# A change to a kernel

A Trainium2 kernel in raw Bass. Each change is traced through the code before it is run; then its result is given, and at the end why.

## The inputs

From the reference program:

~~~python
D_MODEL = 1024
BATCH = 1
SEQ = 256
DEPTH = 2
N_EVEN = (DEPTH + 1) // 2
N_ODD = DEPTH // 2
D_FF = 2816
N_MOD = 9
EPS = 1e-6
ATT_HEADS = 4
ATT_QK_DIM = 64
ATT_V_DIM = 2 * ATT_QK_DIM
QK_COLS = ATT_HEADS * 2 * ATT_QK_DIM
ATT_WIDTH = ATT_HEADS * ATT_V_DIM
Q_BLOCK = 128
POOL_WINDOWS = (2, 4, 8, 16)
POOL_GROUPS = len(POOL_WINDOWS)
POOL_WIDTH = D_MODEL // 2
POOL_GROUP_DIM = POOL_WIDTH // POOL_GROUPS
AB_IN_WIDTH = 2 * QK_COLS + ATT_WIDTH + POOL_WIDTH
MIX_WIDTH = ATT_WIDTH + POOL_WIDTH
CONV_WIDTH = D_MODEL
CONV_K = 3
DEPTH_2 = 1
ROPE_THETA = 500000.0
NORM_EPS = 1e-6
MLA_HEADS = 8
MLA_NOPE = 64
MLA_ROPE = 32
MLA_V = 64
KV_LORA = 4 * MLA_V
Q_LORA = 3 * KV_LORA
ATTN_Q_BLOCK = 128
MOBA_HEADS = 8
MOBA_HD = 64
MOBA_ROT = MOBA_HD // 4
MOBA_BLOCK = 256
MOBA_TOPK = 3
MOBA_Q_CHUNK = 32
N_GROUPS = 4
EXPERTS_PER_GROUP = 8
N_EXPERTS = N_GROUPS * EXPERTS_PER_GROUP
EXPERT_TOPK = 2
EXPERT_FF = 256
EXPERT_BLOCK = 256
IN_WIDTH = sum(IN_SPLITS)
def setup_inputs(seed=0):
    out = dict(first_inputs(seed))
    for name, value in second_inputs(seed + 1).items():
        if name != "x":
            out[name + "_2"] = value
    return out
def setup_inputs(seed=0):
    import zlib
    import numpy as np
    out = dict(_drawn_inputs(seed))
    spreads = {}
    factors = {'qk_norm_g': 3.026,
     'lambda_q1': 8.0,
     'attn_norm_2': 8.0,
     'q_norm_2': 8.0,
     'kv_norm_2': 8.0,
     'ffn_norm_2': 4.344,
     'b_router_group_2': 7.728,
     'b_router_expert_2': 8.0,
     'final_norm_2': 2.805}
    for name, (base, spread) in spreads.items():
        noise = np.random.default_rng([zlib.crc32(name.encode()), seed]).standard_normal(out[name].shape)
        drawn = base * np.exp(spread * noise) if base else spread * noise
        out[name] = jnp.asarray(drawn.astype(out[name].dtype))
    for name, factor in factors.items():
        out[name] = (out[name] * factor).astype(out[name].dtype)
    return out
~~~

## The kernel

This version passes the check below. Parts that the changes do not touch are left out, as marked.

~~~python
from contextlib import ExitStack
import numpy as np
import concourse.bass as bass
from concourse import mybir
F32 = mybir.dt.float32
F32R = mybir.dt.float32r
ALU = mybir.AluOpType
ACT = mybir.ActivationFunctionType
AX_X = mybir.AxisListType.X
P = 128
T = 256
D = 1024
KT = D // P
F = 2816
CH = 256
NCH = F // CH
# ... lines 17 to 19 left out
NMOD = 9
# ... lines 21 to 23 left out
UW = 2048
# ... lines 25 to 31 left out
C_GA, C_GB = C_QB + 1536, C_QB + 1536 + D
STAGES = [
    ("ffn0", NCH), ("mix0", 12), ("ffn1", NCH), ("ffn2", NCH), ("mix1", 16), ("ffn3", NCH),
    ("blk2", 32), ("moe", NE),
]
CHUNKED = ("ffn0", "ffn1", "ffn2", "ffn3", "moe")
KR_UNIT, UQ_UNITS = 4, (12, 13, 14, 15)
def unit_width(stage, u):
    if stage == "blk2" and u == KR_UNIT:
        return KT * MLA_Q
    if stage == "blk2" and u in UQ_UNITS:
        return (QL // P) * 2 * MLA_Q
    return UW
def slot_plan():
    first, widths, chunks, n = {}, [[], [], []], {}, 0
    for stage, units in STAGES:
        first[stage] = [len(w) for w in widths]
        chunks[stage] = n
        if stage in CHUNKED:
# ... lines 51 to 53 left out
        else:
            for u in range(units):
                widths[u % 3].append(unit_width(stage, u))
    return first, widths, chunks
def constants():
    parts, at = [], {}
    def put(name, a):
        a = np.asarray(a, np.float32)
        full = np.zeros((P, a.shape[1]), np.float32)
        full[: a.shape[0]] = a
        at[name] = (sum(x.shape[1] for x in parts), a.shape[1])
        parts.append(full)
# ... lines 66 to 81 left out
    def rope(rot):
        half = rot // 2
        freq = np.power(np.float32(500000.0), -np.arange(half, dtype=np.float32) / np.float32(half)).astype(np.float32)
# ... lines 85 to 113 left out
def build(nc, a, const_dram, out):
# ... lines 115 to 118 left out
    with ctx:
# ... lines 120 to 126 left out
        def sem(name):
            if name not in sem_of:
                sem_of[name] = ctx.enter_context(nc.semaphore(name))
            return sem_of[name]
# ... lines 131 to 133 left out
        ada_raw = sb("ada_raw", [P, 2, UW])
# ... lines 135 to 154 left out
        bada = sb("bada", [P, 2 * NMOD * KT])
        modv = sb("modv", [P, 2 * NMOD * KT])
        ada_sum = sb("ada_sum", [P, D])
# ... lines 158 to 172 left out
        def mod(layer, v, k=None):
            o = (layer * NMOD + v) * KT
            return modv[:, o:o + KT] if k is None else modv[:, o + k:o + k + 1]
# ... lines 176 to 196 left out
        htok_hi = sb_over("htok_hi", "arena", 0, [P, 2, D])
# ... lines 198 to 204 left out
        htok_lo = sb_over("htok_lo", "arena", 4096, [P, 2, D])
        pickT = sb_over("pickT", "exps", 0, [P, NG + 1, T])
        raw_odd = [ada_raw[:, 0, :], ada_raw[:, 1, :], ar(6144, 2048)]
        silu2 = act_tile[:, 0:2 * T].rearrange("p (i n) -> p i n", i=2)
        hid2 = act_tile[:, 2 * T:4 * T].rearrange("p (i n) -> p i n", i=2)
        y_hi = sb_over("y_hi", "hf", 0, [P, D])
        y_lo = sb_over("y_lo", "hf", D, [P, D])
        gates = ada_raw[:, :, :].rearrange("p g (k t) -> p g k t", k=KT)
# ... lines 213 to 216 left out
        high = [sem(f"high{s}") for s in range(3)]
        split = [sem(f"split{s}") for s in range(3)]
# ... lines 219 to 224 stand in the diff
                self.eng, self.n = eng, {}
            def __call__(self, name, k=1):
                self.n[name] = self.n.get(name, 0) + k
                self.eng.wait_ge(sem(name), self.n[name])
        def experts_of(eng, g, step, ends):
# ... lines 230 to 232 left out
            with eng.Fori(0, (tail - head) // 2) as i:
                for half in range(2):
                    step(i * 2 + (e0 + head + half), (head + half) % 2, None)
# ... lines 236 to 238 left out
            return raw_odd[s] if parity else raw[s][:, :]
        BESIDE = {0: (0,), 1: (1,), 2: (2, 3)}
# ... lines 241 to 246 stand in the diff
        def kxn(w, c0, n):
            return w[:, c0:c0 + n].rearrange("(k p) n -> p k n", p=P)
        def dyn(w, c, n=CH):
            return w[:, bass.ds(c * n, n)].rearrange("(k p) n -> p k n", p=P)
        def unit_source(stage, u):
            if stage == "mix0":
                if u < 8:
                    return kxn(a["w_in_ab"][0], (0, 256, 512, 768, 1536, 1792, 1024, 1280)[u], 256)
                return kxn(a["w_out_ab"][0], (u - 8) * 256, 256)
            if stage == "mix1":
                if u < 12:
                    return kxn(a["w_in_c"][0], (D, 2 * D, 0)[u % 3] + (u // 3) * 256, 256)
                return kxn(a["w_out_c"][0], (u - 12) * 256, 256)
            w = a["w_in_2"][0]
            if u < 4:
                return kxn(w, u * 256, 256)
            if u == KR_UNIT:
                return kxn(w, C_KR - MLA_NOPE, MLA_Q)
            if u < 11:
                return kxn(w, C_QB + (u - 5) * 256, 256)
            if u == 11:
                return kxn(a["w_ukv_2"][0], 0, D)
            if u < 16:
                return kxn(a["w_uq_2"][0], (u - 12) * 2 * MLA_Q, 2 * MLA_Q)
            if u < 24:
                return kxn(w, C_GA + (u - 16) * 256, 256)
            if u < 28:
                return kxn(a[("w_o_mla_2", "w_o_moba_2")[u % 2]][0], ((u - 24) // 2) * 512, 512)
            return kxn(a["w_out_2"][0], (u - 28) * 256, 256)
        @block.sync
        def _(sp):
            nsmall = [0]
            def small(dst, src, name="small_landed"):
                sp.dma_start(dst, src).then_inc(sem(name), 16)
            small(xin, a["x"][0].rearrange("(t p) d -> p t d", p=P), "x_landed")
            small(cst[:, :], const_dram[:, 0:late_at], "const_landed")
            sp.wait_ge(sem("rows_cleared"), 1)
            def rows(name, src, cols=slice(0, P)):
                o, n = ROWS[name]
                small(vrows[o:o + n, cols], src, "rows_landed")
# ... lines 287 to 296 left out
            for half in range(2):
                rows("qk_g", a["qk_norm_g"][0], slice(64 * half, 64 * half + 64))
            o, _ = ROWS["lam"]
# ... lines 300 to 313 stand in the diff
                    load_last = last_down.pop()
                    load_last()
                if not isinstance(n, int) or n > 0:
                    sp.wait_ge(split[s], n)
                k = src.shape[1]
                sp.dma_start(raw[s][:, 0:width].rearrange("p (k n) -> p k n", k=k), src).then_inc(landed[s], 16)
# ... lines 320 to 363 stand in the diff
            for g in range(NG):
                small(wrout[:, :, NG + EG * g:NG + EG * g + EG],
# ... lines 366 to 388 stand in the diff
                src_e = e if src_e is None else src_e
                for s, w in enumerate((a["w_exp_gate_2"], a["w_exp_up_2"], a["w_exp_down_2"])):
                    w = w[0, src_e] if isinstance(src_e, int) else w[0, bass.ds(src_e, 1)].rearrange("e k n -> (e k) n")
                    w = w.rearrange("(k p) n -> p k n", p=P)
                    if isinstance(e, int) and e == 0:
                        load(s, b_moe[s], w)
                        continue
                    if not isinstance(e, int) or e > 1:
                        sp.wait_ge(split[s], e + (b_moe[s] - 1))
                    sp.dma_start(weights_of(s, parity).rearrange("p (k n) -> p k n", k=w.shape[1]),
                                 w).then_inc((landed_odd if parity else landed)[s], 16)
            expert(0, 0)
            sp.wait_ge(sem("mixed"), 2)
            small(late, const_dram[:, late_at:], "late_landed")
            expert(1, 1)
            with sp.Fori(0, (NE - 2) // 2) as i:
                for half in range(2):
                    expert(i * 2 + 2 + half, half)
            sp.wait_ge(sem("overflow_known"), 1)
            has_fifth = sp.value_load(overflow[0:1, 0:1], min_val=0, max_val=1)
            base = sp.value_load(overflow[0:1, 1:2], min_val=0, max_val=NE - EG)
            with sp.If(has_fifth > 0):
                with sp.Fori(0, EG // 2) as i:
                    for half in range(2):
                        expert(i * 2 + NE + half, half, base + (i * 2 + half))
            for t in range(2):
                sp.wait_ge(sem("out_ready"), t + 1)
                sp.dma_start(out[0, t * P:(t + 1) * P, :], xout[:, t, :]).then_inc(sem("out_stored"), 16)
            sp.wait_ge(sem("out_stored"), 32)
        @block.gpsimd
        def _(pool):
            wait = Tally(pool)
            n = [0]
            def link(ins):
# ... lines 423 to 429 stand in the diff
                    ins.then_inc(sem("pool_self"), 1)
                    pool.wait_ge(sem("pool_self"), i * 7 + (n_self + done[0]))
# ... lines 432 to 438 stand in the diff
                        if r == 0:
                            ins = pool.tensor_tensor(ada_sum[:, :], w[:, 0, :], w[:, 1, :], ALU.add)
                        else:
                            step(pool.tensor_tensor(w[:, 0, :], w[:, 0, :], w[:, 1, :], ALU.add), i)
# ... lines 443 to 457 stand in the diff
                h = w // 2
                link(pool.tensor_tensor(dst[:, g:4, 16:PADT], src[:, g:4, 16:PADT], src[:, g:4, 16 - h:PADT - h], ALU.add))
# ... lines 460 to 467 left out
                if g == 0:
# ... lines 469 to 475 stand in the diff
            freed = {}
# ... lines 477 to 530 left out
            def linear(stage, u, freed_by=None, xh=hhi, xl=hlo, ready=None, b=None):
                s, b = u % 3, u % 2 if b is None else b
# ... lines 533 to 537 left out
            def token_major(stage, u, freed_by):
# ... lines 539 to 578 left out
            def ada_columns(v):
                pe.wait_ge(ada_used[1], v * 2 + 2)
                if isinstance(v, int) and v > 0 or not isinstance(v, int):
                    pe.wait_ge(sem("mod_ready"), v)
                for k in range(KT):
                    mm = pe.matmul(ps[:, 6, k:k + 1], ada_sum[:, k * P:(k + 1) * P], ones[:, 0:1], start=True, stop=True)
                mm.then_inc(sem("ada_columns_ready"), 1)
                if isinstance(v, int):
                    freed[6] = (sem("mod_ready"), v + 1)
            pe.wait_ge(sem("lam_exp"), 1)
# ... lines 589 to 595 stand in the diff
                    if not (isinstance(c, int) and c + ch == 0):
                        pe.wait_ge(sem("silu_done"), c + ch)
                    halves(0, ps[:, 0, :])
                def up(c):
                    pe.wait_ge(split[1], c + b0[1] + 1)
                    if not (isinstance(c, int) and c + ch == 0):
# ... lines 602 to 611 left out
                def down(c, parity, last=False):
                    if last:
                        wait("last_split")
                    else:
                        pe.wait_ge(split[2], c + b0[2] + 1)
                    pe.wait_ge(sem("hid_split"), c + ch + 1)
                    wh = whi[2][:, :].rearrange("p (k n) -> p k n", k=2)
                    wl = wlo[2][:, :].rearrange("p (k n) -> p k n", k=2)
                    for m in range(KT):
                        if last and m == 4:
                            pe.wait_ge(split[2], c + b0[2] + 1)
                        o = ps[:, 2 + m // 2, (m % 2) * T:(m % 2 + 1) * T]
                        for k in range(2):
                            mm = three(o, wh[:, k, m * P:(m + 1) * P], wl[:, k, m * P:(m + 1) * P],
                                       hidhi[parity][:, k, :], hidlo[parity][:, k, :], False, last and k == 1, shared=True)
                        if last and m in (1, 3, 5):
                            mm.then_inc(sem("out_pair"), 1)
                        if m == 3 and not last:
                            mm.then_inc(sem("down_half"), 1)
                    mm.then_inc(used[2], 1)
# ... lines 632 to 640 left out
                def pair(i, v=None):
                    for half in range(2):
                        c = i * 2 + half
                        gate(c + 1)
                        up(c + 1)
                        down(c, half)
# ... lines 647 to 660 stand in the diff
                    up(c + 1)
                    down(c, c % 2)
                    c += 1
                down(c, c % 2, last=True)
# ... lines 665 to 671 stand in the diff
            def qk_sums(i):
                wait("sq_done")
# ... lines 674 to 693 left out
            def diff_scores(h):
                for half in range(2):
                    rows = slice(64 * half, 64 * half + 64)
                    scores(2 * h + half, q0[rows, h, :], k0[rows, h, :])
            norm_sums()
            first_units(("sq_done", "sq_done"))
            for u in range(8):
                if 1 < u < 6:
                    linear("mix0", u, "sq_done" if u < 4 else "pool_in_ready")
                elif u < 2:
# ... lines 704 to 711 stand in the diff
                    wait("qk_ready", 4)
                    diff_scores(0)
# ... lines 714 to 745 left out
            def output_part(s, b, k, xh, xl, last=False):
                for m in range(2):
                    c = slice(k * 2 * P + m * P, k * 2 * P + (m + 1) * P)
                    mm = three(ps[:, b, m * T:(m + 1) * T], whi[s][:, c], wlo[s][:, c], xh[:, k, :], xl[:, k, :],
                               False, last, shared=True)
                if last:
# ... lines 752 to 764 left out
            for s, b in ((2, 0), (0, 1)):
                for k in range(4):
                    if b == 0 and k % 2 == 0:
                        wait("mix_split")
                    output_part(s, b, k, mhi, mlo, last=(k == 3))
                frees(b, "x_ready")
            for u in (10, 11):
                linear("mix0", u, "x_ready", mhi, mlo)
            def outputs(stage, u0, ready=None):
# ... lines 774 to 783 stand in the diff
                linear("mix1", u, ("evacuated", "v_done", "y_done")[u % 3])
            outputs("mix1", 12, lambda k: wait("mix_split") if k % 2 == 0 else None)
            norm_sums()
            chunked("ffn3")
            norm_sums()
            def rope(r):
# ... lines 790 to 794 left out
                elif r < 5:
                    src = q0[:, 2 * (r - 1):2 * r, :] if r < 3 else k0[:, 2 * (r - 3):2 * (r - 2), :]
                    mm = pe.matmul(ps[:, b, :], c_("swap_moba"), src, start=True, stop=True)
# ... lines 798 to 910 left out
            for half in range(2):
                wait("mixed_split")
                for u in (28, 29):
                    for k in range(4 * half, 4 * half + 4):
                        output_part(u % 3, 2 + u % 2, k, hhi, hlo, last=(k == KT - 1))
                    if half:
# ... lines 917 to 956 left out
            def into_hidden(s, e, p, g):
                pe.wait_ge(split[s], e + (b_moe[s] + 1))
                if s == 0 and (not isinstance(e, int) or e >= 2):
                    pe.wait_ge(sem("moe_hidden"), e - 1)
                hi, lo = block_h(g)
                o = ps[:, p, s * CH:(s + 1) * CH]
                for k in range(KT):
                    if isinstance(e, int) and e == 0 and s == 0:
                        wait("gathered_split")
                    c = slice(k * CH, (k + 1) * CH)
# ... lines 967 to 970 left out
            def hidden_turn(e, p):
                pe.wait_ge(sem("moe_hidden"), e + 1)
                if not isinstance(e, int) or e >= 1:
# ... lines 974 to 977 left out
            def out_of_hidden(e, p, g, j):
# ... lines 979 to 982 left out
                for n in range(2):
                    for k in range(2):
                        hi, lo = (x[p][:, 0, k * P:(k + 1) * P] for x in (hidhi, hidlo))
                        c = slice(k * D + n * 512, k * D + (n + 1) * 512)
# ... lines 987 to 991 left out
            def scatter(g, pairs=range(4)):
                pe.wait_ge(sem("y_split"), g + 1)
                for pr in pairs:
# ... lines 995 to 1060 left out
        def _(act):
            wait = Tally(act)
            turn = [0, 0, 0]
            def split_high(s, n, width=UW, after_use=True):
                act.wait_ge(landed[s], (n + 1) * 16)
                if not isinstance(n, int) or n > 0:
# ... lines 1067 to 1075 left out
            def norm(slots=()):
# ... lines 1077 to 1085 left out
                roots(D, T)
# ... lines 1087 to 1089 left out
            def norm_high(shift):
                for k in range(KT):
                    wait("t_ready")
                    if shift is None:
# ... lines 1094 to 1107 left out
            def chunked(stage):
                b0, ch, count = first[stage], chunk0[stage], NCH
                def gate(c):
                    act.wait_ge(used[0], c + b0[0] + 1)
                    if not (isinstance(c, int) and c + ch == 0):
                        act.wait_ge(sem("hid_done"), c + ch)
                    act.activation(silu[:, :], ps[:, 0, :], ACT.Silu).then_inc(sem("silu_done"), 1)
                def high_hidden(c, parity):
                    act.wait_ge(sem("hid_done"), c + ch + 1)
                    if not (isinstance(c, int) and c < 2):
                        act.wait_ge(used[2], c + b0[2] - 1)
                    act.activation(hidhi[parity][:, :, :], hid[:, :].rearrange("p (k t) -> p k t", k=2), ACT.Copy).then_inc(sem("hid_high"), 1)
                def last_halves():
                    n = b0[2] + count - 1
                    act.wait_ge(landed[2], (n + 1) * 16)
                    act.wait_ge(sem("down_half"), ch + count - 1 - CHUNKED.index(stage))
                    act.activation(columns(whi[2], 0), columns(raw[2], 0), ACT.Copy).then_inc(sem("last_high"), 1)
                    act.wait_ge(used[2], n)
                    act.activation(columns(whi[2], 1), columns(raw[2], 1), ACT.Copy).then_inc(high[2], 1)
                def chunk(c, parity, down=True, last=False):
                    if down:
                        gate(c)
                    split_high(0, c + b0[0] + 1)
                    if not down:
                        gate(c)
                    high_hidden(c, parity)
                    split_high(1, c + b0[1] + 1)
                    if last:
                        last_halves()
                    elif down:
                        split_high(2, c + b0[2])
                chunk(0, 0, down=False)
                with act.Fori(0, (count - 2) // 2) as i:
                    for half in range(2):
                        chunk(i * 2 + 1 + half, (1 + half) % 2)
                for c in range((count - 2) // 2 * 2 + 1, count):
                    chunk(c, c % 2, last=(c == count - 1))
                for s in range(3):
                    turn[s] = b0[s] + count + (s < 2)
# ... lines 1147 to 1150 left out
            def pair(b, rows=P):
                return ps[0:rows, b, :].rearrange("p (n t) -> p n t", n=2)
# ... lines 1153 to 1161 left out
            def o_out(j):
                wait("o_ready")
                copy(hf[:, 2 * j:2 * j + 2, :], pair(6)).then_inc(sem("o_copied"), 1)
                act.activation(sq[:, j, :], ps[:, 6, :], ACT.Square).then_inc(sem("o_read"), 1)
            for u in range(8):
# ... lines 1167 to 1171 left out
                if u < 4:
                    dst = (q0 if u < 2 else k0)[:, 2 * (u % 2):2 * (u % 2) + 2, :]
                    copy(dst, pair(b)).then_inc(sem("qk_copied"), 1)
                    act.activation(sq[:, u % 2, :], ps[:, b, :], ACT.Square).then_inc(sem("sq_done"), 1)
                elif u < 6:
                    copy(pool_in[:, 2 * (u - 4):2 * (u - 4) + 2, 16:PADT], pair(b)).then_inc(sem("pool_in_ready"), 1)
                else:
                    copy(v0[:, :, 256 * (u - 6):256 * (u - 5)], pair(b)).then_inc(sem("v_ready"), 1)
# ... lines 1180 to 1211 left out
            chunked("ffn1")
# ... lines 1213 to 1215 left out
            chunked("ffn2")
# ... lines 1217 to 1234 left out
            chunked("ffn3")
# ... lines 1236 to 1242 left out
            for u in range(11):
                s, b = u % 3, u % 2
                act.wait_ge(used[s], first["blk2"][s] + u // 3 + 1)
                if u < 4:
                    if u >= 2:
                        wait("sums_done")
                    copy(hf[:, 2 * u:2 * u + 2, :], pair(b)).then_inc(sem("latent_copied"), 1)
                    act.activation(sq[:, u % 2, :], ps[:, b, :], ACT.Square).then_inc(sem("sq_done"), 1)
                elif u == KR_UNIT:
                    copy(krope[64:96, :], ps[64:96, b, 0:T]).then_inc(sem("rope_in"), 1)
                elif u < 9:
                    j = u - 5
                    dst = (q0 if j < 2 else k0)[:, 2 * (j % 2):2 * (j % 2) + 2, :]
                    copy(dst, pair(b), MOBA_HD ** -0.5 if j < 2 else 1.0).then_inc(sem("rope_in"), 1)
                else:
                    copy(v0[:, :, 256 * (u - 9):256 * (u - 8)], pair(b)).then_inc(sem("v_ready"), 1)
# ... lines 1259 to 1269 left out
            for j in range(4):
                ins = copy(kA[0:64, 2 * j:2 * j + 2, :], pair(2 + j, 64))
# ... lines 1272 to 1275 left out
            for u in UQ_UNITS:
# ... lines 1277 to 1279 left out
                copy(qA[0:MLA_Q, 2 * i:2 * i + 2, :], pair(b, MLA_Q), MLA_Q ** -0.5).then_inc(sem("rope_in"), 1)
# ... lines 1281 to 1283 left out
            for i in range(17):
                if i + 2 < 16:
                    exps_of(i + 2)
                if i % 2:
# ... lines 1288 to 1290 left out
                    copy(gates[:, g // 4, 2 * (g % 4):2 * (g % 4) + 2, :], pair(u % 2)).then_inc(sem("evacuated"), 1)
# ... lines 1292 to 1331 left out
            def expert_silu(e, p):
                act.wait_ge(used[1], e + (b_moe[1] + 1))
                if not isinstance(e, int) or e >= 2:
                    act.wait_ge(sem("moe_hidden"), e - 1)
                act.activation(silu2[:, p, :], ps[:, p, 0:CH], ACT.Silu).then_inc(sem("moe_silu"), 1)
            def hidden_high(e, p):
                act.wait_ge(sem("moe_turned"), e + 1)
                if not isinstance(e, int) or e >= 2:
# ... lines 1340 to 1384 left out
        def _(dve):
# ... lines 1386 to 1419 left out
            def ada_mod(v):
                dve.wait_ge(sem("ada_columns_ready"), v + 1)
                sl = bass.ds(v * KT, KT) if not isinstance(v, int) else slice(v * KT, (v + 1) * KT)
                dve.tensor_tensor(modv[:, sl], ps[:, 6, 0:KT], bada[:, sl], ALU.add).then_inc(sem("mod_ready"), 1)
# ... lines 1424 to 1426 left out
            def ada_here(v):
                if v:
                    dve.wait_ge(sem("ada_columns_ready"), v)
                for r in range(4):
                    dve.wait_ge(ada_landed[r % 2], (2 * v + r // 2 + 1) * 16)
                    for kk in range(2):
                        k = 2 * r + kk
                        w, c = ada_raw[:, r % 2, kk * D:(kk + 1) * D], cact[:, k:k + 1]
# ... lines 1435 to 1440 left out
                        else:
                            ins.then_inc(ada_used[r % 2], 1)
                            dve.wait_ge(ada_used[r % 2], 2 * v + r // 2 + 1)
# ... lines 1444 to 1447 left out
            ada_mod(0)
            ada_here(1)
            refill(1)
            ada_mod(1)
            def norm(gain, shift, scale=None, final=False, vectors=0, inverted=False, slot=None):
                if scale is not None:
# ... lines 1454 to 1458 left out
                if slot is not None:
# ... lines 1460 to 1462 left out
                def low(k):
                    wait("h_high")
                    if shift is None:
# ... lines 1466 to 1475 left out
            def ng(l, i):
# ... lines 1477 to 1483 stand in the diff
                    dve.wait_ge(used[1], c + b0[1] + 1)
                    dve.tensor_tensor(hid[:, :], silu[:, :], ps[:, 1, :], ALU.mult).then_inc(sem("hid_done"), 1)
                def hidden_low(c, parity):
                    dve.wait_ge(sem("hid_high"), c + ch + 1)
                    dve.tensor_tensor(hidlo[parity][:, :, :], hid[:, :].rearrange("p (k t) -> p k t", k=2),
                                      hidhi[parity][:, :, :].bitcast(F32), ALU.subtract).then_inc(sem("hid_split"), 1)
                def last_halves():
                    wait("last_high")
                    dve.tensor_tensor(columns(wlo[2], 0), columns(raw[2], 0), columns(whi[2], 0).bitcast(F32),
                                      ALU.subtract).then_inc(sem("last_split"), 1)
                    dve.wait_ge(high[2], b0[2] + count)
                    dve.tensor_tensor(columns(wlo[2], 1), columns(raw[2], 1), columns(whi[2], 1).bitcast(F32),
                                      ALU.subtract).then_inc(split[2], 1)
                def chunk(c, parity, down=True, v=None, last=False):
                    split_low(0, c + b0[0] + 1)
                    hidden(c, parity)
                    hidden_low(c, parity)
                    split_low(1, c + b0[1] + 1)
                    if last:
                        last_halves()
                    elif down:
                        split_low(2, c + b0[2])
# ... lines 1506 to 1525 stand in the diff
                if half:
# ... lines 1527 to 1529 left out
                for k in range(KT):
                    src = ps[:, 2 + k // 2, (k % 2) * T:(k % 2 + 1) * T]
                    if k in (0, 2, 4):
                        wait("out_pair")
                    elif k == 6:
                        dve.wait_ge(used[2], first[stage][2] + dict(STAGES)[stage])
                    if scale is None:
# ... lines 1537 to 1540 left out
                    else:
                        ins = stt(xT[:, k, :], src, scale[:, k:k + 1], xT[:, k, :])
                    if k % 2:
                        ins.then_inc(sem("x_ready"), 1)
            def add_units(stage, u0, gate):
                for j in range(4):
                    s, b = (u0 + j) % 3, (u0 + j) % 2 + (2 if stage == "blk2" else 0)
                    dve.wait_ge(used[s], first[stage][s] + (u0 + j) // 3 + 1)
                    if gate is None:
                        dve.tensor_tensor(xT[:, 2 * j:2 * j + 2, :], ps[:, b, :].rearrange("p (n t) -> p n t", n=2),
                                          xT[:, 2 * j:2 * j + 2, :], ALU.add).then_inc(sem("x_ready"), 1)
                    else:
                        stt(xT[:, 2 * j, :], ps[:, b, 0:T], gate[:, 2 * j:2 * j + 1], xT[:, 2 * j, :])
# ... lines 1554 to 1560 stand in the diff
            def mix_low(sl):
                wait("mix_high")
# ... lines 1563 to 1589 left out
            for u in range(8):
                if u == 7:
# ... lines 1592 to 1599 stand in the diff
                difference(h)
                if h < 3:
# ... lines 1602 to 1610 left out
            mix_low(slice(0, 2))
            mix_low(slice(2, 4))
# ... lines 1613 to 1624 stand in the diff
            link(dve.memset(vconv[:, :, 0:2], 0.0))
            for j in range(4):
# ... lines 1627 to 1650 left out
            chunked("ffn3")
            add_output("ffn3", mod(1, 8), half=True, vectors=18)
# ... lines 1653 to 1734 left out
            for j in range(2):
# ... lines 1736 to 1738 left out
                for which in range(2):
# ... lines 1740 to 1744 left out
                    src = ps[:, banks[which]:banks[which] + 2, :].rearrange("p b (n t) -> p (b n) t", n=2)
                    link(dve.tensor_tensor(hf[:, 4 * j:4 * j + 4, :] if which == 0 else g, g, src, ALU.mult))
# ... lines 1747 to 1834 left out
            def expert_hidden(e, p):
                dve.wait_ge(sem("moe_silu"), e + 1)
                if not isinstance(e, int) or e >= 2:
                    dve.wait_ge(sem("moe_turned"), e - 1)
                w = slot_w[:, bass.ds(e, 1)] if not isinstance(e, int) else slot_w[:, e:e + 1]
                stt(hid2[:, p, :], silu2[:, p, :], w, ps[:, p, CH:2 * CH], ALU.mult, ALU.mult).then_inc(sem("moe_hidden"), 1)
# ... lines 1841 to 1848 left out
            def output_add(g, pairs=range(4)):
                for pr in pairs:
# ... lines 1851 to 1899 left out
_INS = ["x", "c", "norm_g", "w_ada", "b_ada", "ffn_wg", "ffn_wu", "ffn_wd", "w_in_ab", "qk_norm_g", "lambda_q1",
# ... lines 1901 to 1904 left out
def kernel(**inputs):
# ... lines 1906 to 1916 left out
    out = nc.dram_tensor("out_0_dram", (1, T, D), F32, kind="ExternalOutput").ap()
# ... lines 1918 to 1920 left out
~~~

## The check

Each version is built for the chip and then run in the instruction-level simulator with its race detector on. The run must end, and the outputs must be finite and agree with the reference within bounds. A version can fail by a data race, a semaphore race, a deadlock, NaN or inf, wrong values, a read of memory that it has not written, or a refusal by the build. The simulator fills memory that was never written with NaN and refuses most reads of bytes that still belong to an earlier tile.

## Change 1, to the kernel above

~~~diff
--- before.py
+++ after.py
@@ -219,6 +219,7 @@
         used = [sem(f"used{s}") for s in range(3)]
         landed_odd = [sem(f"landed_odd{s}") for s in range(3)]
         ada_landed = [sem(f"ada_landed{i}") for i in range(2)]
+        ada_landed_pool = [sem(f"ada_landed_pool{i}") for i in range(2)]
         ada_used = [sem(f"ada_used{i}") for i in range(2)]
         class Tally:
             def __init__(self, eng):
@@ -241,6 +242,11 @@
         def follows(j, ends, n):
             return j is None or not ends or j + n < EG
         b_moe = first["moe"]
+        def ada_load(eng, layer, v, r, landed_in=ada_landed):
+            rows_ = a["w_ada"][layer][r * 256:(r + 1) * 256, :]
+            src = rows_[:, bass.ds(v * D, D)] if not isinstance(v, int) else rows_[:, v * D:(v + 1) * D]
+            eng.dma_start(ada_raw[:, r % 2, :].rearrange("p (k n) -> p k n", k=2),
+                          src.rearrange("(k p) n -> p k n", p=P)).then_inc(landed_in[r % 2], 16)
         block = ctx.enter_context(nc.Block())
         def columns(t, half):
             return t[:, :].rearrange("p (k n) -> p k n", k=2)[:, :, half * UW // 4:(half + 1) * UW // 4]
@@ -300,14 +306,6 @@
             for i, name in enumerate(("lambda_q1", "lambda_k1", "lambda_q2", "lambda_k2")):
                 small(vrows[o + i:o + i + 1, 0:64], a[name], "rows_landed")
             small(brows[:, :, :], a["b_ada"].rearrange("l (r p) -> r l p", p=P), "rows_landed")
-            def ada_load(layer, v, r, n):
-                i = r % 2
-                if not isinstance(n, int) or n > 0:
-                    sp.wait_ge(ada_used[i], n)
-                rows_ = a["w_ada"][layer][r * 256:(r + 1) * 256, :]
-                src = rows_[:, bass.ds(v * D, D)] if not isinstance(v, int) else rows_[:, v * D:(v + 1) * D]
-                sp.dma_start(ada_raw[:, i, :].rearrange("p (k n) -> p k n", k=2),
-                             src.rearrange("(k p) n -> p k n", p=P)).then_inc(ada_landed[i], 16)
             last_down = []
             def load(s, n, src, width=UW):
                 if s == 2 and last_down:
@@ -320,44 +318,30 @@
             def load_unit(stage, u):
                 s = u % 3
                 load(s, first[stage][s] + u // 3, unit_source(stage, u), unit_width(stage, u))
-            def chunk_loads(stage, wg, wu, wd, ada=None):
+            def chunk_loads(stage, wg, wu, wd):
                 b = first[stage]
                 def pair(c):
                     load(0, c + b[0], wg(c))
                     load(1, c + b[1], wu(c))
                 def down(c):
                     load(2, c + b[2], wd(c))
-                layer, v0_, nv = ada if ada else (0, 0, 0)
-                def quarters(half, i):
-                    if ada:
-                        for r in (2 * half, 2 * half + 1):
-                            ada_load(layer, i + v0_, r, i * 2 + 2 * (layer * NMOD + v0_) + r // 2)
                 if stage != "ffn0":
                     pair(0)
                     down(0)
                 pair(1)
-                quarters(0, 0)
-                full = (NCH - 1) // 2 - 1
-                looped = min(full, nv - 1) if nv else full
-                with sp.Fori(0, looped) as i:
-                    for half in range(2):
-                        pair(i * 2 + 2 + half)
-                        quarters(1 - half, i + half)
-                        down(i * 2 + 1 + half)
-                for c in range(2 * looped + 1, NCH - 1):
+                with sp.Fori(1, NCH - 1) as c:
                     pair(c + 1)
-                    if c == 2 * nv - 1:
-                        quarters(1, nv - 1)
                     down(c)
                 last_down.append(lambda: down(NCH - 1))
-            ADA_BEHIND = {4: (7, (0, 1)), 6: (7, (2, 3)), 8: (8, (0, 1)), 10: (8, (2, 3))}
-            def vector_loads(v, quarters=(0, 1, 2, 3)):
-                for r in quarters:
-                    ada_load(v // NMOD, v % NMOD, r, 2 * v + r // 2)
+            def quarters(v, rs):
+                for r in rs:
+                    if 2 * v + r // 2 > 0:
+                        sp.wait_ge(ada_used[r % 2], 2 * v + r // 2)
+                    ada_load(sp, 0, v, r)
             for v in range(2):
-                vector_loads(v, (0, 1))
+                quarters(v, (0, 1))
                 load(v, 0, kxn((a["ffn_wg"], a["ffn_wu"])[v][0, 0], 0, CH))
-                vector_loads(v, (2, 3))
+                quarters(v, (2, 3))
             load(2, 0, a["ffn_wd"][0, 0][0:CH, :].rearrange("(k p) n -> p k n", p=P))
             small(poolw[:, :, :], a["pool_w"][0].rearrange("g c d -> c g d"))
             small(wrout[:, :, 0:NG], a["w_router_group_2"][0].rearrange("(k p) g -> p k g", p=P))
@@ -366,23 +350,21 @@
                       a["w_router_expert_2"][0, g].rearrange("(k p) e -> p k e", p=P))
             small(brout[:, 0:NG], a["b_router_group_2"])
             small(brout[:, NG:NG + NE], a["b_router_expert_2"].rearrange("l g e -> l (g e)"))
-            def dense(stage, layer, j, ada):
+            def dense(stage, layer, j):
                 wg, wu, wd = a["ffn_wg"][layer, j], a["ffn_wu"][layer, j], a["ffn_wd"][layer, j]
                 def down(c):
                     w = wd[bass.ds(c * CH, CH), :] if not isinstance(c, int) else wd[c * CH:(c + 1) * CH, :]
                     return w.rearrange("(k p) n -> p k n", p=P)
                 chunk_loads(stage, lambda c: dyn(wg, c) if not isinstance(c, int) else kxn(wg, c * CH, CH),
-                            lambda c: dyn(wu, c) if not isinstance(c, int) else kxn(wu, c * CH, CH), down, ada)
-            dense("ffn0", 0, 0, (0, 2, 5))
+                            lambda c: dyn(wu, c) if not isinstance(c, int) else kxn(wu, c * CH, CH), down)
+            dense("ffn0", 0, 0)
             for u in range(12):
                 load_unit("mix0", u)
-                if u in ADA_BEHIND:
-                    vector_loads(*ADA_BEHIND[u])
-            dense("ffn1", 0, 1, (1, 0, 5))
-            dense("ffn2", 1, 0, (1, 5, 4))
+            dense("ffn1", 0, 1)
+            dense("ffn2", 1, 0)
             for u in range(16):
                 load_unit("mix1", u)
-            dense("ffn3", 1, 1, None)
+            dense("ffn3", 1, 1)
             for u in range(32):
                 load_unit("blk2", u)
             def expert(e, parity, src_e=None):
@@ -423,7 +405,7 @@
                 n[0] += 1
                 ins.then_inc(sem("pool_self"), 1)
                 pool.wait_ge(sem("pool_self"), n[0])
-            def ada_vectors(v0_, count):
+            def ada_vectors(v0_, count, following):
                 n_self, done = n[0], [0]
                 def step(ins, i):
                     done[0] += 1
@@ -432,7 +414,7 @@
                 def vector(v, i):
                     pool.wait_ge(sem("ada_columns_ready"), v)
                     for r in range(4):
-                        pool.wait_ge(ada_landed[r % 2], v * 32 + (r // 2 + 1) * 16)
+                        pool.wait_ge(ada_landed_pool[r % 2], v * 32 + (r // 2 + 1) * 16 - 64)
                         w = ada_raw[:, r % 2, :].rearrange("p (k n) -> p k n", k=2)
                         c = cact[:, 2 * r:2 * r + 2].rearrange("p (k o) -> p k o", o=1).to_broadcast([P, 2, D])
                         step(pool.tensor_tensor(w, w, c, ALU.mult), i)
@@ -443,15 +425,26 @@
                             ins = pool.tensor_tensor(ada_sum[:, :], ada_sum[:, :], w[:, 0, :], ALU.add)
                         ins.then_inc(ada_used[r % 2], 1)
                         pool.wait_ge(ada_used[r % 2], v * 2 + (r // 2 + 1))
-                with pool.Fori(0, count) as i:
-                    vector(i + v0_, i)
+                        if r < 2:
+                            layer = v0_ // NMOD
+                            ada_load(pool, layer, v - layer * NMOD, r + 2, ada_landed_pool)
+                        elif following:
+                            ada_load(pool, *following(v), r - 2, ada_landed_pool)
+                if count == 1:
+                    vector(v0_, 0)
+                else:
+                    with pool.Fori(0, count) as i:
+                        vector(i + v0_, i)
                 n[0] += 7 * count
             pool.memset(zeros[:, :].bitcast(F32), 0.0).then_inc(sem("zeros_ready"), 1)
             wait("const_landed", 16)
             link(pool.memset(pool_in[:, :, 0:16], 0.0))
             link(pool.memset(pool_a[:, :, 0:16], 0.0))
             link(pool.memset(pool_b[:, :, 0:16], 0.0))
-            ada_vectors(2, 6)
+            for r in range(2):
+                pool.wait_ge(ada_used[r], 4)
+                ada_load(pool, 0, 2, r, ada_landed_pool)
+            ada_vectors(2, 6, lambda v: (0, v + 1))
             wait("pool_in_ready", 2)
             src, dst = pool_in, pool_a
             for g, w in enumerate((2, 4, 8, 16)):
@@ -469,7 +462,9 @@
                     src, dst = pool_a, pool_b
                 else:
                     src, dst = dst, src
-            ada_vectors(8, 18 - 8)
+            ada_vectors(8, 1, lambda v: (1, 0))
+            ada_vectors(9, 8, lambda v: (1, v - (NMOD - 1)))
+            ada_vectors(17, 1, None)
         @block.tensor
         def _(pe):
             wait = Tally(pe)
@@ -589,7 +584,7 @@
             norm_sums()
             ada_columns(0)
             ada_columns(1)
-            def chunked(stage, layer_v=None, nv=5):
+            def chunked(stage, vec=None, skip=0):
                 b0, ch, count = first[stage], chunk0[stage], NCH
                 def gate(c, e=0):
                     pe.wait_ge(split[0], c + b0[0] + 1)
@@ -647,14 +642,10 @@
                     if v is not None:
                         ada_columns(v)
                 pairs = (count - 1) // 2
-                if layer_v is None:
-                    nv = 0
-                else:
-                    with pe.Fori(0, nv) as i:
-                        pair(i, i + layer_v)
-                if nv < pairs:
-                    with pe.Fori(nv, pairs) as i:
-                        pair(i)
+                for i in range(skip):
+                    pair(i)
+                with pe.Fori(skip, pairs) as i:
+                    pair(i, None if vec is None else i + (vec - skip))
                 c = (count - 1) // 2 * 2
                 if c < count - 1:
                     gate(c + 1)
@@ -665,7 +656,7 @@
                 for s in range(3):
                     turn[s] = b0[s] + count
             wait("zeros_ready")
-            chunked("ffn0", 2)
+            chunked("ffn0", 2, skip=1)
             def square_sums(weights, i, b, n=2 * T, start=True, stop=True, o=0):
                 own(b)
                 return pe.matmul(ps[:, b, o:o + n], weights, sq[:, i, 0:n], start=start, stop=stop)
@@ -704,8 +695,8 @@
                     pass
                 else:
                     token_major("mix0", u, "v_ready")
-                if u == 5:
-                    ada_columns(7)
+                if u in (2, 7):
+                    ada_columns(6 + (u == 7))
                 if 1 <= u <= 4:
                     qk_sums(u - 1)
                 if u == 6:
@@ -774,10 +765,9 @@
                 for j in range(4):
                     linear(stage, u0 + j, "x_ready", mhi, mlo, ready if j == 0 else None)
             norm_sums()
-            ada_columns(8)
-            chunked("ffn1", 9)
+            chunked("ffn1", 8)
             norm_sums()
-            chunked("ffn2", 14, 4)
+            chunked("ffn2", 13)
             norm_sums()
             first_units(("evacuated", "v_done"))
             for u in range(2, 12):
@@ -1477,7 +1467,7 @@
                 return col("norm_g", (l * 3 + i) * KT, KT)
             norm(ng(0, 0), mod(0, 0), mod(0, 1), vectors=2, inverted=True)
             refill(2)
-            def chunked(stage, vec=None, nv=5):
+            def chunked(stage, vec=None, skip=0):
                 b0, ch, count = first[stage], chunk0[stage], NCH
                 def hidden(c, parity):
                     dve.wait_ge(sem("silu_done"), c + ch + 1)
@@ -1506,20 +1496,15 @@
                     if v is not None:
                         ada_mod(v)
                 chunk(0, 0, down=False)
-                pairs = (count - 2) // 2
-                if vec is None:
-                    nv = 0
-                else:
-                    with dve.Fori(0, min(nv, pairs)) as i:
-                        for half in range(2):
-                            chunk(i * 2 + 1 + half, (1 + half) % 2, v=i + vec if half else None)
-                if nv < pairs:
-                    with dve.Fori(nv, pairs) as i:
-                        for half in range(2):
-                            chunk(i * 2 + 1 + half, (1 + half) % 2)
-                for c in range(2 * pairs + 1, count):
-                    chunk(c, c % 2, v=vec + nv - 1 if nv > pairs and c == 2 * nv else None,
-                          last=(c == count - 1))
+                def completed(i):
+                    return None if vec is None else i + (vec - skip)
+                for c in range(1, 2 * skip + 1):
+                    chunk(c, c % 2)
+                with dve.Fori(skip, (count - 2) // 2) as i:
+                    for half in range(2):
+                        chunk(i * 2 + 1 + half, (1 + half) % 2, v=completed(i) if half else None)
+                chunk(count - 2, (count - 2) % 2)
+                chunk(count - 1, (count - 1) % 2, v=completed((count - 2) // 2), last=True)
                 for s in range(3):
                     turn[s] = b0[s] + count + (s < 2)
             def add_output(stage, scale=None, half=False, vectors=0):
@@ -1554,7 +1539,7 @@
                         stt(xT[:, 2 * j + 1, :], ps[:, b, T:2 * T], gate[:, 2 * j + 1:2 * j + 2], xT[:, 2 * j + 1, :]).then_inc(sem("x_ready"), 1)
                     if j < 3:
                         refill(s)
-            chunked("ffn0", 2)
+            chunked("ffn0", 2, skip=1)
             add_output("ffn0", mod(0, 2), half=True, vectors=3)
             norm(ng(0, 1), mod(0, 3), mod(0, 4), vectors=5)
             refill(2)
@@ -1592,8 +1577,8 @@
                     negative_max(0)
                     negative_max(1)
                 refill(u % 3)
-                if u == 5:
-                    ada_mod(7)
+                if u in (2, 7):
+                    ada_mod(6 + (u == 7))
                 if 1 <= u <= 4:
                     qk_norm(u - 1)
             for h in range(4):
@@ -1613,12 +1598,11 @@
             add_units("mix0", 8, mod(0, 5))
             norm(ng(0, 2), mod(0, 6), mod(0, 7), vectors=8)
             refill(2)
-            ada_mod(8)
-            chunked("ffn1", 9)
+            chunked("ffn1", 8)
             add_output("ffn1", mod(0, 8), half=True, vectors=9)
             norm(ng(1, 0), mod(1, 0), mod(1, 1), vectors=11)
             refill(2)
-            chunked("ffn2", 14, 4)
+            chunked("ffn2", 13)
             add_output("ffn2", mod(1, 2), half=True, vectors=12)
             norm(ng(1, 1), mod(1, 3), mod(1, 4), vectors=18)
             refill(2)
~~~

### Trace

1. Hunks in order.
 - New semaphores `ada_landed_pool[0..1]`.
 - `ada_load` moves to an outer function taking the engine; it targets `ada_raw[:, r % 2, :]`.
 - SP: `chunk_loads` loses its `quarters`, and the main loop becomes `Fori(1, NCH - 1)`. SP loads only vectors 0 and 1, and `ADA_BEHIND` goes.
 - Pool: `ada_vectors` waits on the new semaphores and issues its own DMAs. Two starting loads are added, and calls become (2,6), (8,1), (9,8), (17,1).
 - PE: `chunked` takes `vec, skip`; `ada_columns(6)` and `(7)` sit at mix0 u = 2 and 7; 8 moves into ffn1; ffn2 starts at 13. Bank 6, `ada_columns_ready` and `mod_ready` are touched.
 - DVE: the matching changes to `chunked` and `ada_mod`.

2. SP weight loads, NCH = 11. After `pair(1)`, c = 1 gives `pair(2)`, `down(1)`; c = 5 gives `pair(6)`, `down(5)`; c = 9 gives `pair(10)`, `down(9)`. `down(10)` stays in `last_down`. The old code looped c = 1..8 (looped = 4) and then did 9, so the order of weight loads is the same. For ffn2 the old `nv` of 4 gave looped = 3 and a tail of c = 7..9, which also comes to 1..9. Could `last_down` be popped inside the new loop? For ffn1 to ffn3 `down(0)` pops it before the loop, and for ffn0 it is empty. Closed.

3. SP's vector loads. v = 0: r = 0,1 wait for nothing, r = 2,3 wait for `ada_used` 1. v = 1: 2, then 3. These are the old `2 * v + r // 2` values. `ada_landed[i]` ends at 64, matching `ada_here`'s `(2 * v + r // 2 + 1) * 16` for v = 1, r = 2 or 3: 64. Closed.

4. Pool's first loads. `pool.wait_ge(ada_used[r], 4)`: does 4 mean DVE has finished both vectors in that half? `ada_here` waits or posts `2 * v + r // 2 + 1`, which is 4 at v = 1, r = 2 or 3. It is DVE's completion increment, so the overwrite of that half is ordered. SP's DMA into the half had landed before DVE read it. Closed.

5. Landing counts. v = 2, r = 0: 64 + 16 - 64 = 16, the starting load. After `ada_used[0]` reaches 5, r + 2 = 2 is loaded into half 0, count 32. r = 1 does the same in half 1. r = 2 waits 64 + 32 - 64 = 32, then loads r = 0 of v = 3, count 48. v = 3, r = 0 waits 96 + 16 - 64 = 48. v = 17, r = 3: 544 + 32 - 64 = 512, and 16 vectors times two loads per half times 16 is 512. The last vector has `following` None, so no load remains without a wait.
 Could two DMAs be in flight on one semaphore? Each load on a half is issued after the wait for its predecessor, so no. The Trainium skill's DMA page warns of exactly that sharing, and that only the full 16 means landed; both are respected.

6. Does a load overwrite bytes Pool still uses? The in-place product is awaited through `pool_self`; the in-place sum of the two halves too; the final read into `ada_sum` increments `ada_used[r % 2]`, and `pool.wait_ge(ada_used[r % 2], v * 2 + (r // 2 + 1))` precedes the DMA. v = 2, r = 0 waits 5, r = 2 waits 6. The wait is on completion, so the eight cores are covered. Closed.

7. Sources. For vectors 2..7, `layer` is 0 and `following` gives (0, v + 1), hence columns up to index 8. Vector 8: quarters 2,3 of (0, 8), then (1, 0). Vectors 9..16: `v - 9` gives 0..7, following `v - 8` gives 1..8. Vector 17: (1, 8). Every vector receives quarters 0,1 from its predecessor and 2,3 from itself. The largest column end is 9 * 1024 = 9216, in bounds. A plain fp32 copy on Pool's queue is legal (no transpose). Each DMA is 128 partitions with two rows of 4 KiB, a small descriptor count. The ring lives in a reserved SBUF carveout, and its setting at the construction of `nc` is among left-out lines.

8. `pool_self`. Steps per vector: 1 + 2 + 2 + 2 = 7. With count 1, i is 0 and `n[0] += 7` follows, so the next call starts at the right number. Closed.

9. Which vectors reach PE? ffn0: `pairs` = 5, skip 1, so pair 0 carries none and i = 1..4 give i + 1 = 2..5. Mix0: 6 and 7. ffn1: 8..12. ffn2: 13..17. Each of 0..17 occurs once, ascending.
 DVE: ffn0 does c = 1, 2 plain, `Fori(1, 4)` gives 2, 3, 4, chunk 9 none, chunk 10 `completed(4)` = 5. ffn1: `Fori(0, 4)` gives 8..11, chunk 10 gives 12. ffn2: 13..16, then 17. Both engines agree on order and place: PE's `ada_columns` follows `down` of c = 2i + 1, and DVE's `ada_mod` follows chunk 2i + 2. Parities of c = 1, 2 are 1, 0, as in the loop.

10. Deadlock in mix0? Pool vector 6 needs `ada_columns_ready` 6, from vector 5 at the end of ffn0. PE at u = 2 waits `ada_used[1]` 14, posted by Pool vector 6, and `mod_ready` 6, from DVE's chunk 10. DVE at u = 2 waits count 7. Pool vector 7 then runs ahead of `wait("pool_in_ready", 2)` with no other need. PE at u = 7 waits `ada_used[1]` 16 and `mod_ready` 7; both precede. DVE at u = 7 reads scores that PE issued at u = 6, then refills and waits count 8, which PE posts at u = 7 without needing anything DVE does after `ada_mod(7)`. Pool vector 8 comes after pooling and waits for 8. No cycle appears.

11. Are the vectors ready before use? `vectors=5` after ffn0: `mod_ready` is 6. mod(0,5) is vector 5, done in ffn0. `vectors=8` before ffn1: vector 7 is done at u = 7. `vectors=9` after ffn1: 13 are done; `vectors=11` too. `vectors=12` and `18` after ffn2: 18 are done. Closed.

12. Bank 6. `ada_columns` writes it without calling `own`. At u = 7 it now comes after `diff_scores(0)`. Does that use bank 6? The bank of `scores` is left out, as is that of `qk_sums`, beside which u = 2 now sits. What is printed is `o_out` reading bank 6 later, and `freed[6] = (sem("mod_ready"), v + 1)` = 8 at u = 7, so an owner coming afterwards waits for DVE's read. Vector 8 in ffn1 follows the o reads through the x and norm chain. Nothing printed makes a conflict.

13. Later reuse of `ada_raw` as `gates` and odd expert slots: Pool finishes both halves before `ada_used[1]` reaches 36, which PE awaits for vector 17; DVE's `mod_ready` 18 precedes the output of ffn2. The reuse is ordered.

14. Weighing: all traced counts close. The riskiest new access is Pool's DMA over the half it just consumed, closed by `pool.wait_ge(ada_used[r % 2], v * 2 + (r // 2 + 1))`. Remaining doubts are unseen: the banks of `scores` and `qk_sums`, and the reservation for Pool's descriptor ring. The forecast is a pass.

Verdict before the run: it passes the check (chance of passing: 80 in 100).

### Result

The version passed the check.

## Why change 1 passed

A near version deadlocked:

~~~text
DeadlockException: Deadlock detected!
simulate(): machine quiescent with 6 timeline(s) still parked — deadlock:
  Core 0: PL waits for PE, PE waits for DVE, DVE waits for ACT, ACT waits for SP, SP waits for PL.
  The program has branches, so an instruction said to be still to come may never run.
  Core 0: PL is stuck at I-13478 (FusedRegOps, just before kernel.py:438): ada_columns_ready (Sem131) is 2 and must be >= 3. PE I-1779 (Matmult, kernel.py:584) would add 1, but comes 58 instructions after I-1715, where PE is stuck; 4 more instructions would add to it.
[cut]
~~~

From that version to this one (the hunks that bear on the fault; 7 others are left out):

~~~diff
--- before.py
+++ after.py
@@ -301,12 +307,4 @@
                 small(vrows[o + i:o + i + 1, 0:64], a[name], "rows_landed")
             small(brows[:, :, :], a["b_ada"].rearrange("l (r p) -> r l p", p=P), "rows_landed")
-            def ada_load(layer, v, r, n):
-                i = r % 2
-                if not isinstance(n, int) or n > 0:
-                    sp.wait_ge(ada_used[i], n)
-                rows_ = a["w_ada"][layer][r * 256:(r + 1) * 256, :]
-                src = rows_[:, bass.ds(v * D, D)] if not isinstance(v, int) else rows_[:, v * D:(v + 1) * D]
-                sp.dma_start(ada_raw[:, i, :].rearrange("p (k n) -> p k n", k=2),
-                             src.rearrange("(k p) n -> p k n", p=P)).then_inc(ada_landed[i], 16)
             last_down = []
             def load(s, n, src, width=UW):
@@ -328,35 +326,21 @@
                 def down(c):
                     load(2, c + b[2], wd(c))
-                layer, v0_, nv = ada if ada else (0, 0, 0)
-                def quarters(half, i):
-                    if ada:
-                        for r in (2 * half, 2 * half + 1):
-                            ada_load(layer, i + v0_, r, i * 2 + 2 * (layer * NMOD + v0_) + r // 2)
                 if stage != "ffn0":
                     pair(0)
                     down(0)
                 pair(1)
-                quarters(0, 0)
-                full = (NCH - 1) // 2 - 1
-                looped = min(full, nv - 1) if nv else full
-                with sp.Fori(0, looped) as i:
-                    for half in range(2):
-                        pair(i * 2 + 2 + half)
-                        quarters(1 - half, i + half)
-                        down(i * 2 + 1 + half)
-                for c in range(2 * looped + 1, NCH - 1):
+                with sp.Fori(1, NCH - 1) as c:
                     pair(c + 1)
-                    if c == 2 * nv - 1:
-                        quarters(1, nv - 1)
                     down(c)
                 last_down.append(lambda: down(NCH - 1))
-            ADA_BEHIND = {2: (7, (0, 1)), 5: (7, (2, 3)), 8: (8, (0, 1)), 10: (8, (2, 3))}
-            def vector_loads(v, quarters=(0, 1, 2, 3)):
-                for r in quarters:
-                    ada_load(v // NMOD, v % NMOD, r, 2 * v + r // 2)
+            def quarters(v, rs):
+                for r in rs:
+                    if 2 * v + r // 2 > 0:
+                        sp.wait_ge(ada_used[r % 2], 2 * v + r // 2)
+                    ada_load(sp, 0, v, r)
             for v in range(2):
-                vector_loads(v, (0, 1))
+                quarters(v, (0, 1))
                 load(v, 0, kxn((a["ffn_wg"], a["ffn_wu"])[v][0, 0], 0, CH))
-                vector_loads(v, (2, 3))
+                quarters(v, (2, 3))
             load(2, 0, a["ffn_wd"][0, 0][0:CH, :].rearrange("(k p) n -> p k n", p=P))
             small(poolw[:, :, :], a["pool_w"][0].rearrange("g c d -> c g d"))
@@ -373,15 +357,13 @@
                     return w.rearrange("(k p) n -> p k n", p=P)
                 chunk_loads(stage, lambda c: dyn(wg, c) if not isinstance(c, int) else kxn(wg, c * CH, CH),
-                            lambda c: dyn(wu, c) if not isinstance(c, int) else kxn(wu, c * CH, CH), down, ada)
-            dense("ffn0", 0, 0, (0, 2, 5))
+                            lambda c: dyn(wu, c) if not isinstance(c, int) else kxn(wu, c * CH, CH), down)
+            dense("ffn0", 0, 0)
             for u in range(12):
                 load_unit("mix0", u)
-                if u in ADA_BEHIND:
-                    vector_loads(*ADA_BEHIND[u])
-            dense("ffn1", 0, 1, (1, 0, 5))
-            dense("ffn2", 1, 0, (1, 5, 4))
+            dense("ffn1", 0, 1)
+            dense("ffn2", 1, 0)
             for u in range(16):
                 load_unit("mix1", u)
-            dense("ffn3", 1, 1, None)
+            dense("ffn3", 1, 1)
             for u in range(32):
                 load_unit("blk2", u)
@@ -444,6 +426,14 @@
                         ins.then_inc(ada_used[r % 2], 1)
                         pool.wait_ge(ada_used[r % 2], v * 2 + (r // 2 + 1))
-                with pool.Fori(0, count) as i:
-                    vector(i + v0_, i)
+                        if r < 2:
+                            layer = v0_ // NMOD
+                            ada_load(pool, layer, v - layer * NMOD, r + 2, ada_landed_pool)
+                        elif following:
+                            ada_load(pool, *following(v), r - 2, ada_landed_pool)
+                if count == 1:
+                    vector(v0_, 0)
+                else:
+                    with pool.Fori(0, count) as i:
+                        vector(i + v0_, i)
                 n[0] += 7 * count
             pool.memset(zeros[:, :].bitcast(F32), 0.0).then_inc(sem("zeros_ready"), 1)
@@ -452,5 +442,8 @@
             link(pool.memset(pool_a[:, :, 0:16], 0.0))
             link(pool.memset(pool_b[:, :, 0:16], 0.0))
-            ada_vectors(2, 6)
+            for r in range(2):
+                pool.wait_ge(ada_used[r], 4)
+                ada_load(pool, 0, 2, r, ada_landed_pool)
+            ada_vectors(2, 6, lambda v: (0, v + 1))
             wait("pool_in_ready", 2)
             src, dst = pool_in, pool_a
~~~

The easiest break is in ffn0. With `skip=1`, PE's pair 0 carries no vector, so `ada_columns(2)` comes only after `down(3)`.

The near version already had this PE schedule, but SP still loaded the vectors between weight chunks. At i = 1, half 0, SP ran `pair(4)`, then `quarters(1, 1)`, then `down(3)`. That quarter waits for `ada_used` at 1 * 2 + 4 + 1 = 7, which Pool posts while processing vector 3. Pool starts vector 3 only at `ada_columns_ready` 3, which is the message's "is 2 and must be >= 3". PE would post it after `down(3)`, whose weights SP had not yet issued. The printed ring closes there: PL, PE, DVE, ACT, SP, PL. The message's excerpt cuts SP's own wait, so the 7 is computed from the removed lines of the diff.

In the kernel before change 1, pair 0 carried vector 2, and `down(1)` had been issued before that wait.

Here `with sp.Fori(1, NCH - 1) as c:` holds only `pair(c + 1)` and `down(c)`. SP's remaining `ada_used` waits are for vectors 0 and 1, which DVE posts. Pool refills each half after its own `pool.wait_ge(ada_used[r % 2], ...)`. The rule comes from the code: on one in-order stream, a load that a consumer's step needs must not sit behind a wait that only that step can lead to releasing.

On a chip. No chip run of this version is shown, and a pass in the simulator leaves that open.

The trace in hindsight. The forecast was right. Step 5's landing counts and step 6's refill after `ada_used` decided it, with step 9 matching PE and DVE.

The trace never tested the ring in ffn0. Step 2 looked only at the order of weight loads and at `last_down`, and step 10 searched for a cycle in mix0 alone. That SP's weight stream no longer waits on Pool is not stated.

Step 2 is false in "For ffn1 to ffn3 `down(0)` pops it before the loop": only ffn2's `down(0)` does, since unit 2 of mix0 and of mix1 has already popped what ffn0 and ffn2 left. Its conclusion, that nothing is popped inside the new loop, still holds.

Step 7 is false in "Every vector receives quarters 0,1 from its predecessor": vector 2 receives them from the starting loads `ada_load(pool, 0, 2, r, ada_landed_pool)`, as step 5 says.

Step 12 rested on left-out lines for the banks of `scores` and `qk_sums`, and step 7 for the descriptor ring; the pass settles these for the simulator only.

To carry over. When a consumer step is moved one loop trip later while another queue interleaves its loads, check in every stage that the load this step needs is not queued behind a wait that only the step itself can lead to releasing.
